# A change to a kernel

A Trainium2 kernel in raw Bass. Each change is traced through the code before it is run; then its result is given, and at the end why.

## The inputs

From the reference program:

~~~python
D_MODEL = 2048
BATCH = 1
SEQ = 256
DEPTH = 1
GLA_HEADS = 4
GLA_DK = D_MODEL // 2 // GLA_HEADS
GLA_DV = D_MODEL // GLA_HEADS
GLA_KEY_WIDTH = GLA_HEADS * GLA_DK
GLA_VAL_WIDTH = GLA_HEADS * GLA_DV
GLA_LOW_RANK = 16
GLA_TAU = 16.0
GLA_CHUNK = 64
GLA_NORM_EPS = 1e-5
LRU_WIDTH = D_MODEL
LRU_BLOCKS = 8
LRU_BLOCK = LRU_WIDTH // LRU_BLOCKS
LRU_C = 8.0
CONV_WIDTH = 4
D_FF = -(-8 * D_MODEL // (3 * 256)) * 256
N_BRANCHES = 2
DEEPNORM_ALPHA = (2 * DEPTH) ** 0.25
DEEPNORM_BETA = (8 * DEPTH) ** -0.25
LN_EPS = 1e-5
SPLIT_SIZES = (GLA_KEY_WIDTH, GLA_KEY_WIDTH, GLA_VAL_WIDTH, GLA_VAL_WIDTH, GLA_LOW_RANK,
               LRU_WIDTH, LRU_WIDTH, N_BRANCHES * D_MODEL)
SPLIT_POINTS = [sum(SPLIT_SIZES[:i + 1]) for i in range(len(SPLIT_SIZES) - 1)]
IN_COLS = sum(SPLIT_SIZES)
kernel_name = "hybrid_gla_rglru_deepnorm"
~~~

The reference program's inputs, by name, type and shape:

~~~text
x: float32 [1, 256, 2048]
w_in: float32 [1, 2048, 14352]
gla_w_alpha: float32 [1, 16, 1024]
gla_b_alpha: float32 [1, 1024]
gla_norm_g: float32 [1, 512]
gla_w_o: float32 [1, 2048, 2048]
conv_w: float32 [1, 4, 2048]
conv_b: float32 [1, 2048]
lru_w_a: float32 [1, 8, 256, 256]
lru_b_a: float32 [1, 2048]
lru_w_x: float32 [1, 8, 256, 256]
lru_b_x: float32 [1, 2048]
lru_lambda: float32 [1, 2048]
rnn_w_o: float32 [1, 2048, 2048]
w_out: float32 [1, 2048, 2048]
ln1_g: float32 [1, 2048]
ln1_b: float32 [1, 2048]
w_gate_up: float32 [1, 2048, 11264]
w_down: float32 [1, 5632, 2048]
ln2_g: float32 [1, 2048]
ln2_b: float32 [1, 2048]
~~~

## The kernel

This version passes the check below. Parts that the changes do not touch are left out, as marked.

~~~python
from contextlib import ExitStack
import numpy as np
import concourse.bass as bass
# ... lines 4 to 9 stand in the diff
D = 2048
T = 256
TT = T // P
KT = D // P
HEADS = 4
DK = 256
# ... lines 16 to 18 left out
RANK = 16
TAU = 16.0
LRU_C = 8.0
CONV = 4
FF = 5632
# ... lines 24 to 33 left out
RING = 4
SLOTS = 8
GROUP = 256
N_RX, N_LG, N_HEAD, N_B, N_A, N_OUT, N_FFN, N_DOWN = 4, 1, 16, 8, 8, 4, FF // GROUP, FF // P // 4
# ... lines 38 to 41 left out
I_A = I_B + N_B
I_OUT = I_A + N_A
# ... lines 44 to 47 left out
G_HEAD = G_RX + 2 * N_RX
G_B = G_HEAD + 6 * HEADS
G_A = G_B + 2 * N_B
G_FFN = G_A + 2 * N_A
G_END = G_FFN + 2 * N_FFN
PAR = {}
_at = 0
for _name, _n in (("conv_w", CONV * KT), ("conv_b", KT), ("b_a", KT), ("b_x", KT), ("lambda", KT),
                  ("b_alpha", HEADS * DK // P), ("norm_g", DV // P), ("ln1_g", KT), ("ln1_b", KT)):
    PAR[_name] = _at
    _at += _n
N_PAR = _at
FREE = 1
LOG1P_TERMS = 9
class Steps:
    def __init__(self, eng, sem, trip=0, per=0):
        self.eng, self.sem, self.base, self.n, self.per = eng, sem, trip * per, 0, per
    def step(self, instruction):
        instruction.then_inc(self.sem, 1)
        self.n += 1
    def wait(self):
        self.eng.wait_ge(self.sem, self.base + self.n)
    def end(self):
        assert self.n == self.per, (self.n, self.per)
def build(nc, x, w_in, w_alpha, w_o, lru_w, rnn_o, w_out, w_gu, w_down, params, ln1_g, ln1_b, ln2_g, ln2_b, out):
    with ExitStack() as ctx:
        def sb(name, shape, dt=F32, stack=ctx):
            return stack.enter_context(nc.sbuf_tensor(name, shape, dt))
        def sem(name):
            return ctx.enter_context(nc.semaphore(name))
        raw = sb("raw", [P, RING, PIECE])
        w_hi = sb("w_hi", [P, RING, PIECE], F32R)
        w_lo = sb("w_lo", [P, RING, PIECE], F32R)
        x_t = sb("x_t", [P, KT, 2 * T], F32R)
# ... lines 82 to 87 stand in the diff
            lr_raw = sb("lr_raw", [P, KT, P], stack=st)
            lr_hi = sb("lr_hi", [P, KT, P], F32R, stack=st)
            lr_lo = sb("lr_lo", [P, KT, P], F32R, stack=st)
            x_in = sb("x_in", [P, TT, D], stack=st)
        with ExitStack() as st:
            gates_pre = sb("gates_pre", [P, KT, 2 * T], stack=st)
        with ExitStack() as st:
            h_ff = sb("h_ff", [P, FF // P, T], stack=st)
            tok_g1 = sb("tok_g1", [P, D], stack=st)
            tok_b1 = sb("tok_b1", [P, D], stack=st)
        o_t = sb("o_t", [P, KT, 2 * T], F32R)
        b_t = sb("b_t", [P, KT, 2 * T], F32R)
        with ExitStack() as st:
            merged = sb("merged", [P, KT, T], stack=st)
            yb = sb("yb", [P, 2, T], stack=st)
            stage = sb("stage", [P, 4, 2 * T], F32R, stack=st)
            res = sb("res", [P, TT, D], stack=st)
            ln_t = sb("ln_t", [P, 2, 4, P], stack=st)
            stats = sb("stats", [P, TT, 4, 6], stack=st)
            mv = sb("mv", [P, TT, 4], stack=st)
        with ExitStack() as st:
            rx_pad = sb("rx_pad", [P, 2, 2, T + CONV - 1], stack=st)
# ... lines 110 to 127 stand in the diff
        e_pos = sb("e_pos", [P, 2, T])
        e_neg = sb("e_neg", [P, 2, T])
        qk_dec = sb("qk_dec", [P, 2, 2, T])
        k_end = sb("k_end", [P, 2, T])
        k_end_t = sb("k_end_t", [P, TT, DK])
# ... lines 133 to 135 left out
        o_sq = ri[:, :, :].rearrange("p a (b t) -> p a b t", b=4)
        o_g = qk_dec[:, :, :, :].rearrange("p a b t -> p (a b) t")
        raw_landed = [sem(f"raw_landed{s}") for s in range(RING)]
# ... lines 139 to 145 stand in the diff
        lam_exp = sem("lam_exp")
        dve_pro, dve_rx, dve_head, dve_ln = sem("dve_pro"), sem("dve_rx"), sem("dve_head"), sem("dve_ln")
        lam_pre = sem("lam_pre")
# ... lines 149 to 157 stand in the diff
        v_out, chunk_done, state_ready, o_done = sem("v_out"), sem("chunk_done"), sem("state_ready"), sem("o_done")
        sq_ready, ms_done, og_ready, og_hi, og_lo = (
            sem("sq_ready"), sem("ms_done"), sem("og_ready"), sem("og_hi"), sem("og_lo"))
        act_ready, b_ready, b_hi, b_lo = sem("act_ready"), sem("b_ready"), sem("b_hi"), sem("b_lo")
        gated, merged_ready, ff_ready = sem("gated"), sem("merged_ready"), sem("ff_ready")
        stage_hi, stage_ready = sem("stage_hi"), sem("stage_ready")
        res_landed, tok_landed, z_ready, mv_ready, z_norm = (
            sem("res_landed"), sem("tok_landed"), sem("z_ready"), sem("mv_ready"), sem("z_norm"))
        ln_turned, ln_out, ln_hi, ln_lo = sem("ln_turned"), sem("ln_out"), sem("ln_hi"), sem("ln_lo")
# ... lines 167 to 172 stand in the diff
            return par[:, bass.ds(PAR[name] + i, n)]
        block = ctx.enter_context(nc.Block())
        @block.sync
        def _(sp):
            w_in_v = w_in.rearrange("(k p) c -> p k c", p=P)
            for c in range(4):
                sp.dma_start(x_in[:, :, c * 512:(c + 1) * 512],
                             x[:, c * 512:(c + 1) * 512].rearrange("(t p) d -> p t d", p=P)).then_inc(x_landed[c], 16)
            sp.dma_start(par[:, :], params).then_inc(par_landed, 16)
            def load(it, p, source, first=False):
                if not first:
                    sp.wait_ge(lo_ready, SLOTS * it + p - RING + 1)
# ... lines 185 to 188 left out
                sp.dma_start(dst, source).then_inc(raw_landed[s], 16)
            def columns(w, it, half, col, first=False):
                for q in range(4):
                    load(it, 4 * half + q, w[:, 4 * q:4 * q + 4, bass.ds(col, GROUP)], first)
# ... lines 193 to 199 stand in the diff
                columns(w_in_v, j + I_RX, 1, rx(j, 1))
            for p in range(SLOTS):
                load(I_LG, p, lru_w[p])
            w_v = w_in.rearrange("(q k p) c -> q p k c", p=P, k=2)
            with sp.Fori(0, HEADS) as j:
                it = 4 * j + I_HEAD
                columns(w_in_v, it, 0, COL_Q + DK * j)
                columns(w_in_v, it, 1, COL_K + DK * j)
                for p in range(SLOTS):
                    load(it + 1, p, w_v[p, :, :, bass.ds(COL_V + DV * j, DV)])
                columns(w_in_v, it + 2, 0, COL_G + DV * j)
                columns(w_in_v, it + 2, 1, COL_G + DV * j + GROUP)
                columns(w_in_v, it + 3, 0, COL_RY + 2 * GROUP * j)
# ... lines 213 to 225 stand in the diff
                    load(j + I_OUT, p, w_rows[bass.ds(4 * j + p // 2, 1), p % 2].rearrange("a p c -> (a p) c"))
            w_gu_v = w_gu.rearrange("(k p) c -> p k c", p=P)
            with sp.Fori(0, N_FFN) as j:
                columns(w_gu_v, j + I_FFN, 0, GROUP * j)
                columns(w_gu_v, j + I_FFN, 1, FF + GROUP * j)
            w_rows2 = w_down.rearrange("(k p) (h c) -> k h p c", p=P, c=PIECE)
            with sp.Fori(0, N_DOWN) as j:
                for p in range(SLOTS):
                    load(j + I_DOWN, p, w_rows2[bass.ds(4 * j + p // 2, 1), p % 2].rearrange("a p c -> (a p) c"))
            sp.wait_ge(pool_res, TT)
            sp.dma_start(tok_g1[:, :], ln2_g.to_broadcast([P, D])).then_inc(ln2_landed, 16)
            sp.dma_start(tok_b1[:, :], ln2_b.to_broadcast([P, D])).then_inc(ln2_landed, 16)
            for tt in range(TT):
                for ready, part in ((out_ready, slice(0, LN_DVE)), (out_ready_pool, slice(LN_DVE, D))):
                    sp.wait_ge(ready, tt + 1)
                    sp.dma_start(out[tt * P:(tt + 1) * P, part], res[:, tt, part]).then_inc(stored, 16)
            sp.wait_ge(stored, 16 * 2 * TT)
        @block.tensor
        def _(pe):
            def mm(o, w, m, start, stop):
                return nc.tensor.matmul(o, w, m, start=start, stop=stop)
            def arrived(it, p):
                pe.wait_ge(lo_ready, SLOTS * it + p + 1)
# ... lines 249 to 264 left out
            def group(it, half, moving, g, after=()):
                if g is not None:
                    pe.wait_ge(group_read, g - 1)
                for q in range(4):
                    piece(it, 4 * half + q, moving, 2 * half)
                    if q < len(after) and after[q]:
                        after[q]()
# ... lines 272 to 303 left out
            for p in range(SLOTS):
                arrived(I_LG, p)
                s, base = p % RING, 4 * (p % 2)
                if p == 0:
                    pe.wait_ge(group_read, G_HEAD)
                if p == 1:
                    pe.wait_ge(lr_ready, 1)
                if p >= 2:
                    pe.wait_ge(lg_read, p - 1)
                pe.wait_ge(conv_lo, FREE + p + 1)
                for kt in range(2):
                    for g in range(4):
                        w = slice(kt * 512 + g * P, kt * 512 + (g + 1) * P)
                        last = tile_product(base + g, w_hi[:, s, w], w_lo[:, s, w], b_t[:, 2 * p + kt, :],
                                            kt == 0, kt == 1)
                last.then_inc(piece_done, 1)
            pe.wait_ge(lg_read, SLOTS)
# ... lines 321 to 327 stand in the diff
                    r.then_inc(alpha_done, 1)
                def keys_and_scores():
                    pe.wait_ge(dec_ready, FREE + 3 * j + 3)
                    pe.wait_ge(alpha_out, j + 1)
                    for tt in range(TT):
                        for c in range(2):
                            nc.tensor.transpose(psum[:, 4, tt * DK + c * P:tt * DK + (c + 1) * P],
# ... lines 335 to 342 left out
                def chunk(n):
# ... lines 344 to 349 left out
                    else:
                        pe.wait_ge(state_ready, FREE + 3 * j + n)
# ... lines 352 to 362 left out
                def mean_square():
# ... lines 364 to 368 left out
                group(it, 0, x_t, g, (alpha,))
                group(it, 1, x_t, g + 1)
                for p in range(SLOTS):
                    arrived(it + 1, p)
                    if p == 0:
                        pe.wait_ge(og_ready, FREE + 2 * j)
                    for i in range(2):
# ... lines 376 to 392 stand in the diff
                    if p % 2 == 0:
                        pe.wait_ge(stage_ready, done + p // 2 + 1)
                    r = token_tile(p, 0, stage[:, p // 2, :], lambda tt, n: 4 * tt + 2 * (p % 2) + n, 2,
                                   first_it and p < 2, last_it and p >= SLOTS - 2)
                    r.then_inc(piece_done, 1)
            pe.wait_ge(group_read, G_FFN)
            token_major(I_OUT, 0, False, True)
# ... lines 400 to 414 left out
            pe.wait_ge(group_read, G_END)
# ... lines 416 to 420 left out
        def _(act):
            A = nc.scalar.activation
            def split(it, p, ahead=RING):
                s = p % RING
                if ahead:
                    act.wait_ge(piece_done, SLOTS * it + p + 1)
                act.wait_ge(raw_landed[s], 32 * it + 16 * ((p + ahead) // RING + 1))
                A(w_hi[:, s, :], raw[:, s, :], ACT.Copy).then_inc(hi_ready, 1)
# ... lines 429 to 437 left out
            act.wait_ge(lrw_landed, 16)
            A(lr_hi[:, :, :], lr_raw[:, :, :], ACT.Copy).then_inc(lr_hi_ready, 1)
            act.wait_ge(lam_pre, 1)
            A(lamt[:, 1, :], lamt[:, 0, :], ACT.Exp, scale=-1.0).then_inc(lam_exp, 1)
            with act.Fori(0, N_RX) as j:
                for p in range(SLOTS):
                    split(j + I_RX, p)
                    if p % 4 == 3:
                        half = p // 4
                        copy_corr(half)
                        act.wait_ge(group_read, 2 * j + half + 1)
                        act.wait_ge(conv_lo, FREE + 2 * j + half)
                        for c in range(2):
                            t = 4 * j + 2 * half + c
                            r = A(conv_y[:, c, :], rx_pad[:, half, c, 0:T], ACT.Identity,
                                  bias=pcol("conv_b", t), scale=pcol("conv_w", t))
                            r.then_inc(tap0, 1)
                    if p in (5, 7):
                        half = p // 7
                        act.wait_ge(conv_out, 2 * j + half + 1)
                        A(b_t[:, bass.ds(4 * j + 2 * half, 2), 0:T], conv_y[:, :, :], ACT.Copy).then_inc(conv_hi, 1)
            act.wait_ge(lr_done, 1)
            A(corr[0:RANK, 0, :], psum[0:RANK, 4, T:2 * T], ACT.Copy).then_inc(lr_corr, 1)
            for p in range(SLOTS):
                split(I_LG, p)
                if p == 0:
                    act.wait_ge(lr_ready, 1)
                act.wait_ge(lg_read, p)
# ... lines 466 to 508 stand in the diff
                        A(e_neg[:, :, :], bc[:, :, :], ACT.Exp, scale=-1.0 / TAU).then_inc(e_neg_ready, 1)
                    if p == 1:
# ... lines 511 to 527 stand in the diff
                    if p % 4 == 3:
                        half = p // 4
                        copy_corr(half)
                        act.wait_ge(group_read, 6 * j + G_HEAD + 3 + half)
                        if half == 0:
# ... lines 533 to 569 stand in the diff
            def token_major(it, j, source, last_it):
                for p in range(SLOTS):
                    if not (last_it and p >= SLOTS - RING and source is h_ff):
                        split(it, p)
                    if p % 2 == 1 and not last_it:
                        m = p // 2
                        act.wait_ge(piece_done, SLOTS * it + p + 1)
# ... lines 577 to 580 left out
            for tt in range(TT):
                act.wait_ge(ln_inv, tt + 1)
                A(mv[:, tt, 2:3], mv[:, tt, 2:3], ACT.Sqrt).then_inc(ln_root, 1)
                act.wait_ge(mv_ready, tt + 1)
                A(res[:, tt, :], res[:, tt, :], ACT.Identity, bias=mv[:, tt, 3:4], scale=mv[:, tt, 2:3])\
                    .then_inc(z_norm, 1)
            for n in range(8):
# ... lines 588 to 593 stand in the diff
                    if p == 3:
                        copy_corr(0)
                        act.wait_ge(group_read, 2 * j + G_FFN + 1)
                        act.wait_ge(ff_ready, FREE + j)
                        A(yb[:, :, :], gsum[:, :, :], ACT.Silu).then_inc(act_ready, 1)
                    if p == 7:
                        copy_corr(1)
            act.wait_ge(ff_ready, FREE + N_FFN)
# ... lines 602 to 606 left out
            for tt in range(TT):
                act.wait_ge(ln_inv, TT + tt + 1)
                A(mv[:, tt, 2:3], mv[:, tt, 2:3], ACT.Sqrt).then_inc(ln_root, 1)
# ... lines 610 to 613 left out
        def _(dve):
            tt_op, ts_op, stt = nc.vector.tensor_tensor, nc.vector.tensor_scalar, nc.vector.scalar_tensor_tensor
            def split(it, p, ahead=RING):
                s = p % RING
                dve.wait_ge(hi_ready, SLOTS * it + p + ahead + 1)
                tt_op(w_lo[:, s, :], raw[:, s, :], w_hi[:, s, :].bitcast(F32), ALU.subtract).then_inc(lo_ready, 1)
            def group_sum(to, half, g):
                dve.wait_ge(corr_out, g + 1)
# ... lines 622 to 628 stand in the diff
            pro.step(nc.vector.memset(one_col[:, :], 1.0))
            for q in range(KT // 2):
                dve.wait_ge(x_hi_out, q + 1)
                tt_op(x_t[:, 2 * q:2 * q + 2, T:2 * T], psum[:, q, :].rearrange("p (k t) -> p k t", k=2),
                      x_t[:, 2 * q:2 * q + 2, 0:T].bitcast(F32), ALU.subtract).then_inc(x_lo_out, 1)
# ... lines 634 to 636 left out
            tt_op(lr_lo[:, :, :], lr_raw[:, :, :], lr_hi[:, :, :].bitcast(F32), ALU.subtract).then_inc(lr_lo_ready, 1)
            dve.wait_ge(par_landed, 16)
            lam = pcol("lambda", 0, KT)
            stt(lamt[:, 0, :], lam, -1.0, lam, ALU.mult, ALU.max).then_inc(lam_pre, 1)
# ... lines 641 to 643 left out
            pro.wait()
            pro.step(nc.vector.reciprocal(s_, s_))
            pro.wait()
            pro.step(tt_op(s_, s_, y, ALU.mult))
            pro.wait()
            pro.step(tt_op(z_, s_, s_, ALU.mult))
            pro.step(nc.vector.memset(acc, 1.0 / (2 * LOG1P_TERMS - 1)))
            for n in range(LOG1P_TERMS - 2, -1, -1):
                pro.wait()
                pro.step(tt_op(acc, acc, z_, ALU.mult))
                pro.wait()
                pro.step(ts_op(acc, acc, 1.0 / (2 * n + 1), None, ALU.add))
            pro.wait()
            pro.step(tt_op(acc, acc, s_, ALU.mult))
            pro.step(ts_op(y, lam, -1.0, 0.0, ALU.mult, ALU.max))
            pro.wait()
            pro.step(ts_op(y, y, -LRU_C, None, ALU.mult))
            pro.wait()
            pro.step(stt(acc, acc, -2.0 * LRU_C, y, ALU.mult, ALU.add))
            pro.wait()
            per = 2 * 2 * (CONV - 2)
            with dve.Fori(0, N_RX) as j:
                own = Steps(dve, dve_rx, j, per)
                for p in range(SLOTS):
                    split(j + I_RX, p)
                    if p % 4 == 3:
# ... lines 670 to 672 left out
                        tt_op(rx_pad[:, half, :, CONV - 1:], psum[:, 2 * half:2 * half + 2, 0:T],
                              corr[:, 2 * half:2 * half + 2, :], ALU.add).then_inc(group_read, 1)
                        for k in range(1, CONV):
                            if k == 1:
                                dve.wait_ge(tap0, 2 * b + 2)
                            else:
                                own.wait()
# ... lines 680 to 692 left out
            tt_op(lr_t[:, :], psum[0:RANK, 4, 0:T], corr[0:RANK, 0, :], ALU.add).then_inc(lr_ready, 1)
            for p in range(SLOTS):
                split(I_LG, p)
                dve.wait_ge(lg_corr, p + 1)
                for g, name in enumerate(("b_a", "b_x")):
                    for c in range(2):
                        t = 2 * p + c
# ... lines 700 to 729 stand in the diff
                        dve.wait_ge(dec_ready, FREE + 3 * j)
                        for c in range(2):
                            own.step(ts_op(e_pos[:, c, :], psum[:, 4, c * T:(c + 1) * T], pcol("b_alpha", 2 * j + c), None,
                                           ALU.add))
                        own.wait()
                        stt(e_neg[:, :, :], e_pos[:, :, :], -1.0, e_pos[:, :, :], ALU.mult, ALU.max).then_inc(alpha_out, 1)
                    if p == 2:
# ... lines 737 to 742 stand in the diff
                        dve.wait_ge(mask_ready, 1)
                        dve.wait_ge(k_diff, FREE + j)
# ... lines 745 to 758 stand in the diff
                        dve.wait_ge(e_pos_ready, j + 1)
                        dve.wait_ge(group_read, g + 2)
                        dve.wait_ge(og_lo, FREE + j)
                        stt(qk_dec[:, 0, :, :], q_h[:, :, :], DK ** -0.5, e_pos[:, :, :], ALU.mult, ALU.mult)\
                            .then_inc(dec_ready, 1)
                        dve.wait_ge(e_neg_ready, j + 1)
                        tt_op(qk_dec[:, 1, :, :], k_h[:, :, :], e_neg[:, :, :], ALU.mult).then_inc(dec_ready, 1)
# ... lines 766 to 777 stand in the diff
                        dve.wait_ge(state_ready, FREE + 3 * j + n)
                        for c in range(2):
                            if n == 0:
                                r = nc.vector.tensor_copy(state[:, c, :], psum[:, 6 + c, :])
                            else:
                                at = n * CHUNK + CHUNK - 1
# ... lines 784 to 805 stand in the diff
                                      rstd[:, tt:tt + 1, :].to_broadcast([P, 4, P]), ALU.mult)
                            r.then_inc(o_done, 1)
                        dve.wait_ge(o_done, FREE + 2 * j + 2)
                        dve.wait_ge(act_ready, 4 * j + 2)
                        for b in range(4):
# ... lines 811 to 817 stand in the diff
                            .then_inc(og_lo, 1)
                    if p % 4 == 3:
                        half = p // 4
                        dve.wait_ge(act_ready, 4 * j + 2 + half)
# ... lines 822 to 828 stand in the diff
                        tile = bass.ds(4 * j + 2 * half, 2)
                        tt_op(b_t[:, tile, T:2 * T], gsum[:, :, :], b_t[:, tile, 0:T].bitcast(F32), ALU.subtract)\
                            .then_inc(b_lo, 1)
                own.end()
            dve.wait_ge(b_lo, FREE + 2 * HEADS)
            for k, base in enumerate((I_B, I_A)):
                gb = G_B + 2 * k * N_B
                with dve.Fori(0, N_B) as j:
                    for p in range(SLOTS):
# ... lines 838 to 846 stand in the diff
                            if k == 0:
                                tt_op(to, gsum[:, :, :], yb[:, :, :], ALU.mult).then_inc(merged_ready, 1)
                            else:
                                tt_op(yb[:, :, :], gsum[:, :, :], yb[:, :, :], ALU.mult).then_inc(gated, 1)
                                dve.wait_ge(gated, j + 1)
                                tt_op(to, to, yb[:, :, :], ALU.add).then_inc(merged_ready, 1)
# ... lines 853 to 864 left out
            def norm_stats(n, tt, end):
                own = Steps(dve, dve_ln)
                own.n = n
                for b in range(4):
                    dve.wait_ge(piece_done, SLOTS * end - 1 + b // 2)
# ... lines 870 to 874 left out
                    own.wait()
                    own.step(nc.vector.bn_stats(stats[:, tt, b, :], z))
                own.wait()
                own.step(nc.vector.bn_aggr(mv[:, tt, 0:2], stats[:, tt, :, :].rearrange("p b s -> p (b s)")))
                own.wait()
# ... lines 880 to 911 left out
            with dve.Fori(0, N_FFN) as j:
                for p in range(SLOTS):
                    split(j + I_FFN, p)
                    if p == 3:
                        dve.wait_ge(ff_ready, FREE + j)
                        group_sum(gsum[:, :, :], 0, 2 * j + G_FFN)
                    if p == 7:
                        dve.wait_ge(act_ready, j + 4 * HEADS + 2 * N_B + 1)
                        group_sum(gsum[:, :, :], 1, 2 * j + G_FFN + 1)
                        dve.wait_ge(group_read, 2 * j + G_FFN + 2)
                        tt_op(h_ff[:, bass.ds(2 * j, 2), :], gsum[:, :, :], yb[:, :, :], ALU.mult)\
                            .then_inc(ff_ready, 1)
            dve.wait_ge(ff_ready, FREE + N_FFN)
# ... lines 925 to 934 left out
            for tt in range(TT):
                dve.wait_ge(z_norm, TT + tt + 1)
                o = res[:, tt, 0:LN_DVE]
                tt_op(o, o, tok_g1[:, 0:LN_DVE], ALU.mult).then_inc(scaled, 1)
                dve.wait_ge(scaled, tt + 1)
                tt_op(o, o, tok_b1[:, 0:LN_DVE], ALU.add).then_inc(out_ready, 1)
        @block.gpsimd
        def _(pool):
            pool.memset(ident[:, :], 0.0).then_inc(pool_set, 1)
            pool.memset(ones_dv[:, :], 1.0 / DV).then_inc(consts, 1)
            pool.memset(chunk_mask[:, :], 1.0).then_inc(pool_set, 1)
            pool.wait_ge(pool_set, 2)
# ... lines 947 to 957 stand in the diff
                    pool.affine_select(out=s, in_=s, compare_op=ALU.is_ge, fill=0.0, base=0,
                                       pattern=[[0, TT], [1, CHUNK]], channel_multiplier=-1).then_inc(sc_masked, 1)
            pool.wait_ge(tok_landed, 32)
            pool.wait_ge(ln_turned, 8)
            for tt in range(TT):
                z = res[:, tt, :]
                pool.tensor_tensor(z, z, tok_g1[:, :], ALU.mult).then_inc(res_step, 1)
                pool.wait_ge(res_step, 2 * tt + 1)
                pool.tensor_tensor(z, z, tok_b1[:, :], ALU.add).then_inc(res_step, 1)
                pool.wait_ge(res_step, 2 * tt + 2)
                pool.tensor_scalar(z, z, ALPHA, None, ALU.mult).then_inc(pool_res, 1)
            pool.wait_ge(ln2_landed, 32)
            for tt in range(TT):
                pool.wait_ge(z_norm, TT + tt + 1)
                o = res[:, tt, LN_DVE:D]
                pool.tensor_tensor(o, o, tok_g1[:, LN_DVE:D], ALU.mult).then_inc(res_step, 1)
                pool.wait_ge(res_step, 2 * TT + tt + 1)
                pool.tensor_tensor(o, o, tok_b1[:, LN_DVE:D], ALU.add).then_inc(out_ready_pool, 1)
# ... lines 976 to 1000 left out
~~~

## The check

Each version is built for the chip and then run in the instruction-level simulator with its race detector on. The run must end, and the outputs must be finite and agree with the reference within bounds. A version can fail by a data race, a semaphore race, a deadlock, NaN or inf, wrong values, a read of memory that it has not written, or a refusal by the build. The simulator fills memory that was never written with NaN and refuses most reads of bytes that still belong to an earlier tile.

## Change 1, to the kernel above

~~~diff
--- before.py
+++ after.py
@@ -4,6 +4,7 @@
 from concourse import mybir
 F32 = mybir.dt.float32
 F32R = mybir.dt.float32r
+BF16 = mybir.dt.bfloat16
 ALU = mybir.AluOpType
 ACT = mybir.ActivationFunctionType
 P = 128
@@ -82,6 +83,8 @@
         par = sb("par", [P, N_PAR])
         ident = sb("ident", [P, P])
         corr = sb("corr", [P, 4, T])
+        one_col = sb("one_col", [P, 1])
+        scratch = sb("scratch", [P, 2])
         gsum = sb("gsum", [P, 2, T])
         psum = ctx.enter_context(nc.psum_tensor("psum", [P, 8, 2 * T], F32))
         with ExitStack() as st:
@@ -110,18 +113,16 @@
             conv_y = sb("conv_y", [P, 2, T], stack=st)
         v_h = sb("v_h", [P, TT, DV])
         state = sb("state", [P, 2, DV])
-        alpha_w = sb("alpha_w", [RANK, HEADS * DK])
         alpha_cur = sb("alpha_cur", [RANK, DK])
         lr_t = sb("lr_t", [RANK, T])
         lru_c = sb("lru_c", [P, KT])
         lamt = sb("lamt", [P, 4, KT])
         ri = sb("ri", [P, 2, 2 * T])
-        lru_a = sb("lru_a", [P, 2, T])
-        lru_m = sb("lru_m", [P, 2, T])
+        lru_a = sb("lru_a", [P, 4, T])
+        lru_m = sb("lru_m", [P, 4, T])
         h_lru = sb("h_lru", [P, 4, T])
         ones_dv = sb("ones_dv", [P, P])
-        one_col = sb("one_col", [P, 1])
-        chunk_mask = sb("chunk_mask", [P, 2 * T])
+        chunk_mask = sb("chunk_mask", [P, 2 * T], BF16)
         q_h = sb("q_h", [P, 2, T])
         k_h = sb("k_h", [P, 2, T])
         bc = sb("bc", [P, 2, T])
@@ -139,7 +140,7 @@
         hi_ready, lo_ready, piece_done = sem("hi_ready"), sem("lo_ready"), sem("piece_done")
         corr_out, group_read = sem("corr_out"), sem("group_read")
         x_landed = [sem(f"x_landed{c}") for c in range(4)]
-        par_landed, lrw_landed, alphaw_landed = sem("par_landed"), sem("lrw_landed"), sem("alphaw_landed")
+        par_landed, lrw_landed, alpha_landed = sem("par_landed"), sem("lrw_landed"), sem("alpha_landed")
         consts, x_turned, x_hi_out, x_lo_out = sem("consts"), sem("x_turned"), sem("x_hi_out"), sem("x_lo_out")
         lr_hi_ready, lr_lo_ready, lr_done, lr_corr, lr_ready = (
             sem("lr_hi_ready"), sem("lr_lo_ready"), sem("lr_done"), sem("lr_corr"), sem("lr_ready"))
@@ -149,9 +150,10 @@
         conv_out, conv_hi, conv_lo = sem("conv_out"), sem("conv_hi"), sem("conv_lo")
         tap0 = sem("tap0")
         lg_corr, lg_read = sem("lg_corr"), sem("lg_read")
-        alpha_staged, alpha_done, alpha_out, ls_exp, ls_ln, bc_ready = (
-            sem("alpha_staged"), sem("alpha_done"), sem("alpha_out"), sem("ls_exp"), sem("ls_ln"), sem("bc_ready"))
-        gates_sig, decay_exp, decay_sq, h_ready = sem("gates_sig"), sem("decay_exp"), sem("decay_sq"), sem("h_ready")
+        alpha_done, alpha_out, ls_exp, ls_ln, bc_ready = (
+            sem("alpha_done"), sem("alpha_out"), sem("ls_exp"), sem("ls_ln"), sem("bc_ready"))
+        gates_e, gates_ready, ix_ready = sem("gates_e"), sem("gates_ready"), sem("ix_ready")
+        decay_exp, decay_sq, h_ready = sem("decay_exp"), sem("decay_sq"), sem("h_ready")
         e_pos_ready, e_neg_ready, k_diff, e_end_ready, dec_ready = (
             sem("e_pos_ready"), sem("e_neg_ready"), sem("k_diff"), sem("e_end_ready"), sem("dec_ready"))
         kt_done, kt_out, sc_out, sc_masked = sem("kt_done"), sem("kt_out"), sem("sc_out"), sem("sc_masked")
@@ -167,6 +169,7 @@
         pool_res, res_step, ln2_landed = sem("pool_res"), sem("res_step"), sem("ln2_landed")
         scaled, out_ready, out_ready_pool, stored = sem("scaled"), sem("out_ready"), sem("out_ready_pool"), sem("stored")
         gap_ready, gap_root, rms_inv, rms_root = sem("gap_ready"), sem("gap_root"), sem("rms_inv"), sem("rms_root")
+        table_ready = sem("table_ready")
         ln_inv, ln_root = sem("ln_inv"), sem("ln_root")
         pool_set, mask_ready = sem("pool_set"), sem("mask_ready")
         def pcol(name, i, n=1):
@@ -193,7 +196,6 @@
             rx = lambda j, half: COL_RX + 2 * GROUP * j + GROUP * half
             columns(w_in_v, 0, 0, rx(0, 0), first=True)
             sp.dma_start(lr_raw[:, :, :], w_in_v[:, :, COL_LR:COL_LR + P]).then_inc(lrw_landed, 16)
-            sp.dma_start(alpha_w[:, :], w_alpha).then_inc(alphaw_landed, 16)
             columns(w_in_v, 0, 1, rx(0, 1))
             with sp.Fori(1, N_RX) as j:
                 columns(w_in_v, j + I_RX, 0, rx(j, 0))
@@ -213,13 +215,9 @@
                 columns(w_in_v, it + 3, 1, COL_RY + 2 * GROUP * j + GROUP)
             for base, n, w, col in ((I_B, N_B, rnn_o, COL_GB), (I_A, N_A, w_o, COL_GA)):
                 w = w.rearrange("(k p) c -> p k c", p=P)
-                with sp.Fori(0, n) as j:
-                    columns(w, j + base, 0, GROUP * j)
-                    columns(w_in_v, j + base, 1, col + GROUP * j)
-            sp.wait_ge(piece_done, SLOTS * I_OUT)
-            sp.dma_start(res[:, :, :], x.rearrange("(t p) d -> p t d", p=P)).then_inc(res_landed, 16)
-            sp.dma_start(tok_g1[:, :], ln1_g.to_broadcast([P, D])).then_inc(tok_landed, 16)
-            sp.dma_start(tok_b1[:, :], ln1_b.to_broadcast([P, D])).then_inc(tok_landed, 16)
+                with sp.Fori(base, base + n) as it:
+                    columns(w_in_v, it, 0, GROUP * it + (col - GROUP * base))
+                    columns(w, it, 1, GROUP * it - GROUP * base)
             w_rows = w_out.rearrange("(k p) (h c) -> k h p c", p=P, c=PIECE)
             with sp.Fori(0, N_OUT) as j:
                 for p in range(SLOTS):
@@ -321,7 +319,7 @@
             with pe.Fori(0, HEADS) as j:
                 it, g = 4 * j + I_HEAD, 6 * j + G_HEAD
                 def alpha():
-                    pe.wait_ge(alpha_staged, j + 1)
+                    pe.wait_ge(alpha_landed, 16 * j + 16)
                     pe.wait_ge(o_done, FREE + 2 * j)
                     for c in range(2):
                         r = mm(psum[:, 4, c * T:(c + 1) * T], alpha_cur[:, c * P:(c + 1) * P], lr_t[:, :], True, True)
@@ -376,17 +374,17 @@
                         r = token_tile(p, i * DV, x_t[:, 2 * p + i, :], lambda tt, n: 6 + tt, 1,
                                        p == 0 and i == 0, p == SLOTS - 1 and i == 1)
                     r.then_inc(piece_done, 1)
-                    if p == 5:
+                    if p == 4:
                         keys_and_scores()
                 group(it + 2, 0, x_t, g + 2, (None, lambda: chunk(0), None, lambda: chunk(1)))
                 group(it + 2, 1, x_t, g + 3, (None, lambda: chunk(2), None, lambda: chunk(3)))
-                group(it + 3, 0, x_t, g + 4, (None, None, mean_square))
+                group(it + 3, 0, x_t, g + 4, (None, mean_square))
                 group(it + 3, 1, x_t, g + 5)
-            pe.wait_ge(b_lo, FREE + 2 * HEADS)
             for base, gb, n, act in ((I_B, G_B, N_B, b_t), (I_A, G_A, N_A, o_t)):
                 with pe.Fori(0, n) as j:
-                    group(j + base, 0, act, 2 * j + gb)
-                    group(j + base, 1, x_t, 2 * j + gb + 1)
+                    group(j + base, 0, x_t, 2 * j + gb)
+                    pe.wait_ge(b_lo, FREE + 2 * HEADS)
+                    group(j + base, 1, act, 2 * j + gb + 1)
             def token_major(it, done, last_it, first_it):
                 for p in range(SLOTS):
                     arrived(it, p)
@@ -466,43 +464,42 @@
                 A(corr[:, :, :], psum[:, 4 * (p % 2):4 * (p % 2) + 4, T:2 * T], ACT.Copy).then_inc(lg_corr, 1)
             with act.Fori(0, HEADS) as j:
                 it = 4 * j + I_HEAD
-                def gates(m):
-                    t = 4 * j + 2 * m
+                def gates_exp(m):
                     act.wait_ge(lg_read, SLOTS)
                     if m == 0:
                         act.wait_ge(ms_done, FREE + j)
                     else:
-                        act.wait_ge(h_ready, FREE + 2 * j + 1)
-                    A(ri[:, :, :], gates_pre[:, bass.ds(t, 2), :], ACT.Sigmoid).then_inc(gates_sig, 1)
+                        act.wait_ge(ix_ready, 2 * j + 1)
+                    A(ri[:, :, :], gates_pre[:, bass.ds(4 * j + 2 * m, 2), :], ACT.Exp, scale=-1.0)\
+                        .then_inc(gates_e, 1)
                 def decays(m):
-                    act.wait_ge(gates_sig, 2 * j + m + 1)
-                    act.wait_ge(h_ready, FREE + 2 * j + m)
+                    act.wait_ge(gates_ready, 2 * j + m + 1)
+                    act.wait_ge(h_ready, FREE + j)
                     for f, to in ((ACT.Exp, lru_a), (ACT.Tanh, lru_m)):
                         for c in range(2):
                             scale = lru_c[:, bass.ds(4 * j + 2 * m + c, 1)]
-                            A(to[:, c, :], ri[:, c, 0:T], f, scale=scale).then_inc(decay_exp, 1)
+                            A(to[:, 2 * m + c, :], ri[:, c, 0:T], f, scale=scale).then_inc(decay_exp, 1)
                     act.wait_ge(decay_exp, 8 * j + 4 * m + 4)
-                    A(ri[:, :, 0:T], lru_a[:, :, :], ACT.Square).then_inc(decay_sq, 1)
-                def gap_sqrt(m):
-                    act.wait_ge(gap_ready, 2 * j + m + 1)
-                    A(lru_m[:, :, :], lru_m[:, :, :], ACT.Sqrt, scale=-1.0).then_inc(gap_root, 1)
+                    A(ri[:, :, 0:T], lru_a[:, 2 * m:2 * m + 2, :], ACT.Square).then_inc(decay_sq, 1)
                 for p in range(SLOTS):
                     split(it, p)
                     if p == 0:
-                        gates(0)
+                        gates_exp(0)
                     if p == 1:
                         decays(0)
                     if p == 2:
                         act.wait_ge(alpha_out, j + 1)
                         A(e_neg[:, :, :], e_neg[:, :, :], ACT.Exp, scale=-1.0).then_inc(ls_exp, 1)
-                        act.wait_ge(ls_exp, j + 1)
-                        A(e_neg[:, :, :], e_neg[:, :, :], ACT.Ln, bias=one_col[:, 0:1]).then_inc(ls_ln, 1)
                     if p % 4 == 3:
                         copy_corr(p // 4)
                     if p == 3:
-                        gap_sqrt(0)
-                for p in range(SLOTS):
-                    split(it + 1, p)
+                        gates_exp(1)
+                    if p == 5:
+                        decays(1)
+                    if p == 6:
+                        act.wait_ge(ls_exp, j + 1)
+                        A(e_neg[:, :, :], e_neg[:, :, :], ACT.Ln, bias=one_col[:, 0:1]).then_inc(ls_ln, 1)
+                for p in range(SLOTS):
                     if p == 0:
                         act.wait_ge(bc_ready, j + 1)
                         A(e_pos[:, :, :], bc[:, :, :], ACT.Exp, scale=1.0 / TAU).then_inc(e_pos_ready, 1)
@@ -511,17 +508,16 @@
                         act.wait_ge(k_diff, FREE + j + 1)
                         A(k_end[:, :, :], k_end[:, :, :], ACT.Exp, scale=-1.0 / TAU).then_inc(e_end_ready, 1)
                     if p == 3:
-                        gates(1)
-                    if p == 4:
-                        decays(1)
+                        act.wait_ge(gap_ready, 2 * j + 2)
+                        A(lru_m[:, :, :], lru_m[:, :, :], ACT.Sqrt, scale=-1.0).then_inc(gap_root, 1)
+                    split(it + 1, p)
                     if p == 6:
-                        gap_sqrt(1)
-                    if p == 7:
                         act.wait_ge(kt_done, j + 1)
                         A(scores[:, :, :], psum[:, 5, 0:2 * CHUNK].rearrange("p (t i) -> p t i", t=TT), ACT.Copy)\
                             .then_inc(sc_out, 1)
                         A(k_end_t[:, :, :], psum[:, 4, :].rearrange("p (t c) -> p t c", t=TT), ACT.Copy)\
                             .then_inc(kt_out, 1)
+                    if p == 7:
                         A(v_h[:, :, :], psum[:, 6:8, :], ACT.Copy).then_inc(v_out, 1)
                 for p in range(SLOTS):
                     split(it + 2, p)
@@ -533,37 +529,42 @@
                             act.wait_ge(og_ready, FREE + 2 * j)
                         A(silu_g[:, 2 * half:2 * half + 2, :], gsum[:, :, :], ACT.Silu).then_inc(act_ready, 1)
                 for p in range(SLOTS):
-                    if p == 6:
+                    if p == 5:
                         act.wait_ge(og_ready, FREE + 2 * j + 2)
                     split(it + 3, p)
                     if p == 0:
                         act.wait_ge(chunk_done, 4 * j + 4)
-                        act.wait_ge(h_ready, FREE + 2 * j + 2)
+                        act.wait_ge(h_ready, FREE + j + 1)
                         A(o_sq, psum[:, 4:6, :].rearrange("p t (b i) -> p t b i", b=4), ACT.Square).then_inc(sq_ready, 1)
-                    if p == 4:
+                    if p == 2:
                         act.wait_ge(rms_inv, j + 1)
                         A(rstd[:, :, :], rstd[:, :, :], ACT.Sqrt).then_inc(rms_root, 1)
-                    if p == 6:
+                    if p == 5:
                         A(o_t[:, bass.ds(4 * j, 4), 0:T], o_g, ACT.Copy).then_inc(og_hi, 1)
                     if p % 4 == 3:
                         half = p // 4
                         copy_corr(half)
                         act.wait_ge(group_read, 6 * j + G_HEAD + 5 + half)
                         A(gsum[:, :, :], gsum[:, :, :], ACT.Gelu_apprx_tanh).then_inc(act_ready, 1)
-                        act.wait_ge(b_ready, 2 * j + half + 1)
+                        act.wait_ge(b_ready, FREE + 2 * j + half + 1)
                         A(b_t[:, bass.ds(4 * j + 2 * half, 2), 0:T], gsum[:, :, :], ACT.Copy).then_inc(b_hi, 1)
             def stage_tile(m, source):
                 A(stage[:, m, 0:T], source, ACT.Copy).then_inc(stage_hi, 1)
+            A(scratch[:, 0:1], one_col[:, :], ACT.Sigmoid).then_inc(table_ready, 1)
             for k, base in enumerate((I_B, I_A)):
                 with act.Fori(0, N_B) as j:
                     for p in range(SLOTS):
                         split(j + base, p)
                         if p == 3:
                             copy_corr(0)
+                            act.wait_ge(group_read, 2 * j + G_B + 2 * k * N_B + 1)
+                            A(gsum[:, :, :], gsum[:, :, :], ACT.Sigmoid).then_inc(act_ready, 1)
                         if p == 7:
                             copy_corr(1)
-                            act.wait_ge(group_read, 2 * j + G_B + 2 * k * N_B + 2)
-                            A(gsum[:, :, :], gsum[:, :, :], ACT.Sigmoid).then_inc(act_ready, 1)
+            act.wait_ge(piece_done, SLOTS * I_OUT)
+            act.dma_start(res[:, :, :], x.rearrange("(t p) d -> p t d", p=P)).then_inc(res_landed, 16)
+            act.dma_start(tok_g1[:, :], ln1_g.to_broadcast([P, D])).then_inc(tok_landed, 16)
+            act.dma_start(tok_b1[:, :], ln1_b.to_broadcast([P, D])).then_inc(tok_landed, 16)
             act.wait_ge(merged_ready, FREE + 2 * N_B)
             for m in range(4):
                 stage_tile(m, merged[:, m, :])
@@ -588,6 +589,7 @@
                 tt, b = n // 4, n % 4
                 act.wait_ge(ln_out, n + 1)
                 A(x_t[:, 4 * b:4 * b + 4, tt * P:(tt + 1) * P], ln_t[:, n % 2, :, :], ACT.Copy).then_inc(ln_hi, 1)
+            A(scratch[:, 1:2], scratch[:, 0:1], ACT.Silu).then_inc(table_ready, 1)
             with act.Fori(0, N_FFN) as j:
                 for p in range(SLOTS):
                     split(j + I_FFN, p)
@@ -622,7 +624,7 @@
                 tt_op(to, psum[:, 2 * half:2 * half + 2, 0:T], corr[:, 2 * half:2 * half + 2, :], ALU.add)\
                     .then_inc(group_read, 1)
             for free in (state_ready, dec_ready, k_diff, o_done, og_ready, h_ready, b_lo, conv_lo, merged_ready,
-                         ff_ready, og_lo):
+                         ff_ready, og_lo, b_ready):
                 dve.sem_inc(free, FREE)
             pro = Steps(dve, dve_pro)
             pro.step(nc.vector.memset(rx_pad[:, :, :, 0:CONV - 1], 0.0))
@@ -700,30 +702,38 @@
                         r = stt(gates_pre[:, t, g * T:(g + 1) * T], psum[:, 4 * (p % 2) + 2 * g + c, 0:T],
                                 pcol(name, t), corr[:, 2 * g + c, :], ALU.add, ALU.add)
                 r.then_inc(lg_read, 1)
-            per = 2 * 3 + 2 + 1 + 1
+            per = 2 + 2 + 1 + 2 + 1 + 1
             with dve.Fori(0, HEADS) as j:
                 it, g = 4 * j + I_HEAD, 6 * j + G_HEAD
                 own = Steps(dve, dve_head, j, per)
+                def sigmoid(m):
+                    dve.wait_ge(gates_e, 2 * j + m + 1)
+                    own.step(ts_op(ri[:, :, :], ri[:, :, :], 1.0, None, ALU.add))
+                    own.wait()
+                    nc.vector.reciprocal(ri[:, :, :], ri[:, :, :]).then_inc(gates_ready, 1)
                 def lru_input(m):
-                    tile = bass.ds(4 * j + 2 * m, 2)
+                    tile, two = bass.ds(4 * j + 2 * m, 2), slice(2 * m, 2 * m + 2)
                     dve.wait_ge(decay_sq, 2 * j + m + 1)
-                    stt(lru_m[:, :, :], ri[:, :, 0:T], 1.0, lru_m[:, :, :], ALU.add, ALU.mult).then_inc(gap_ready, 1)
-                    dve.wait_ge(b_lo if m == 0 else h_ready, FREE + 2 * j + m)
-                    own.step(tt_op(gsum[:, :, :], b_t[:, tile, 0:T].bitcast(F32), b_t[:, tile, T:2 * T].bitcast(F32),
+                    stt(lru_m[:, two, :], ri[:, :, 0:T], 1.0, lru_m[:, two, :], ALU.add, ALU.mult)\
+                        .then_inc(gap_ready, 1)
+                    dve.wait_ge(b_ready, FREE + 2 * j)
+                    own.step(tt_op(h_lru[:, two, :], b_t[:, tile, 0:T].bitcast(F32), b_t[:, tile, T:2 * T].bitcast(F32),
                                    ALU.add))
                     own.wait()
-                    own.step(tt_op(gsum[:, :, :], gsum[:, :, :], ri[:, :, T:2 * T], ALU.mult))
-                def lru_scan(m):
-                    dve.wait_ge(gap_root, 2 * j + m + 1)
+                    tt_op(h_lru[:, two, :], h_lru[:, two, :], ri[:, :, T:2 * T], ALU.mult).then_inc(ix_ready, 1)
+                def lru_scan():
+                    dve.wait_ge(gap_root, j + 1)
+                    dve.wait_ge(ix_ready, 2 * j + 2)
+                    own.step(tt_op(h_lru[:, :, :], h_lru[:, :, :], lru_m[:, :, :], ALU.mult))
                     own.wait()
-                    own.step(tt_op(gsum[:, :, :], gsum[:, :, :], lru_m[:, :, :], ALU.mult))
-                    own.wait()
-                    for c in range(2):
-                        r = nc.vector.tensor_tensor_scan(h_lru[:, 2 * m + c, :], lru_a[:, c, :], gsum[:, c, :], 0.0,
+                    for c in range(4):
+                        r = nc.vector.tensor_tensor_scan(h_lru[:, c, :], lru_a[:, c, :], h_lru[:, c, :], 0.0,
                                                          ALU.mult, ALU.add)
                     r.then_inc(h_ready, 1)
                 for p in range(SLOTS):
                     split(it, p)
+                    if p == 0:
+                        sigmoid(0)
                     if p == 1:
                         dve.wait_ge(alpha_done, j + 1)
                         dve.wait_ge(state_ready, FREE + 3 * j)
@@ -737,6 +747,11 @@
                         lru_input(0)
                     if p == 3:
                         group_sum(q_h[:, :, :], 0, g)
+                        sigmoid(1)
+                    if p == 6:
+                        lru_input(1)
+                    if p == 7:
+                        group_sum(k_h[:, :, :], 1, g + 1)
                         dve.wait_ge(ls_ln, j + 1)
                         own.step(stt(e_pos[:, :, :], e_pos[:, :, :], 0.0, e_neg[:, :, :], ALU.min, ALU.subtract))
                         own.wait()
@@ -745,14 +760,10 @@
                         nc.vector.tensor_tensor_scan(bc[:, :, :].rearrange("p c t -> p (c t)"), chunk_mask[:, :],
                                                      e_pos[:, :, :].rearrange("p c t -> p (c t)"), 0.0,
                                                      ALU.mult, ALU.add).then_inc(bc_ready, 1)
-                    if p == 4:
-                        lru_scan(0)
                         dve.wait_ge(bc_ready, j + 1)
                         v = lambda t: t[:, :, :].rearrange("p c (n t) -> p (c n) t", t=CHUNK)
                         tt_op(v(k_end), v(bc), v(bc)[:, :, CHUNK - 1:CHUNK].to_broadcast([P, 2 * NCHUNK, CHUNK]),
                               ALU.subtract).then_inc(k_diff, 1)
-                    if p == 7:
-                        group_sum(k_h[:, :, :], 1, g + 1)
                 for p in range(SLOTS):
                     split(it + 1, p)
                     if p == 1:
@@ -766,12 +777,9 @@
                     if p == 2:
                         dve.wait_ge(e_end_ready, j + 1)
                         tt_op(k_end[:, :, :], k_h[:, :, :], k_end[:, :, :], ALU.mult).then_inc(dec_ready, 1)
-                    if p == 5:
-                        lru_input(1)
-                    if p == 7:
-                        lru_scan(1)
-                for p in range(SLOTS):
-                    split(it + 2, p)
+                    if p == 4:
+                        lru_scan()
+                for p in range(SLOTS):
                     if p in (2, 4, 6):
                         n = p // 2 - 1
                         dve.wait_ge(chunk_done, 4 * j + n + 1)
@@ -784,22 +792,23 @@
                                 r = stt(state[:, c, :], state[:, c, :], e_pos[:, c, at:at + 1], psum[:, 6 + c, :],
                                         ALU.mult, ALU.add)
                         r.then_inc(state_ready, 1)
+                    split(it + 2, p)
                     if p % 4 == 3:
                         half = p // 4
                         if half == 0:
-                            dve.wait_ge(h_ready, FREE + 2 * j + 2)
+                            dve.wait_ge(b_lo, FREE + 2 * j)
                         else:
                             dve.wait_ge(act_ready, 4 * j + 1)
                         group_sum(gsum[:, :, :], half, g + 2 + half)
                 for p in range(SLOTS):
                     split(it + 3, p)
-                    if p == 3:
+                    if p == 2:
                         dve.wait_ge(ms_done, FREE + j + 1)
                         own.step(ts_op(rstd[:, :, :], psum[:, 6, 0:T].rearrange("p (t i) -> p t i", t=TT), EPS, None,
                                        ALU.add))
                         own.wait()
                         nc.vector.reciprocal(rstd[:, :, :], rstd[:, :, :]).then_inc(rms_inv, 1)
-                    if p == 5:
+                    if p == 4:
                         dve.wait_ge(rms_root, j + 1)
                         for tt in range(TT):
                             r = tt_op(o_g[:, :, tt * P:(tt + 1) * P], psum[:, 4 + tt, :].rearrange("p (b i) -> p b i", b=4),
@@ -811,7 +820,7 @@
                             r = stt(o_g[:, b, :], o_g[:, b, :], pcol("norm_g", b), silu_g[:, b, :], ALU.mult, ALU.mult)
                             if b % 2:
                                 r.then_inc(og_ready, 1)
-                    if p == 7:
+                    if p == 6:
                         dve.wait_ge(og_hi, j + 1)
                         tile = bass.ds(4 * j, 4)
                         tt_op(o_t[:, tile, T:2 * T], o_g, o_t[:, tile, 0:T].bitcast(F32), ALU.subtract)\
@@ -822,7 +831,7 @@
                         dve.wait_ge(b_lo, FREE + 2 * j + half)
                         group_sum(gsum[:, :, :], half, g + 4 + half)
                         dve.wait_ge(act_ready, 4 * j + 3 + half)
-                        dve.wait_ge(h_ready, FREE + 2 * j + 2)
+                        dve.wait_ge(h_ready, FREE + j + 1)
                         tt_op(gsum[:, :, :], gsum[:, :, :], h_lru[:, 2 * half:2 * half + 2, :], ALU.mult)\
                             .then_inc(b_ready, 1)
                         dve.wait_ge(b_hi, 2 * j + half + 1)
@@ -838,9 +847,9 @@
                         split(j + base, p)
                         if p == 3:
                             dve.wait_ge(merged_ready, FREE + j + k * N_B)
-                            group_sum(yb[:, :, :], 0, 2 * j + gb)
+                            group_sum(gsum[:, :, :], 0, 2 * j + gb)
                         if p == 7:
-                            group_sum(gsum[:, :, :], 1, 2 * j + gb + 1)
+                            group_sum(yb[:, :, :], 1, 2 * j + gb + 1)
                             dve.wait_ge(group_read, 2 * j + gb + 2)
                             dve.wait_ge(act_ready, j + 4 * HEADS + k * N_B + 1)
                             to = merged[:, bass.ds(2 * j, 2), :]
@@ -947,11 +956,10 @@
             pool.affine_select(out=ident[:, :], in_=ident[:, :], compare_op=ALU.not_equal, fill=1.0, base=0,
                                pattern=[[-1, P]], channel_multiplier=1).then_inc(consts, 1)
             pool.memset(chunk_mask[:, :].rearrange("p (n t) -> p n t", t=CHUNK)[:, :, 0:1], 0.0).then_inc(mask_ready, 1)
-            pool.wait_ge(alphaw_landed, 16)
             for j in range(HEADS):
-                if j:
+                if j > 0:
                     pool.wait_ge(alpha_done, j)
-                pool.tensor_copy(alpha_cur[:, :], alpha_w[:, DK * j:DK * (j + 1)]).then_inc(alpha_staged, 1)
+                pool.dma_start(alpha_cur[:, :], w_alpha[:, DK * j:DK * (j + 1)]).then_inc(alpha_landed, 16)
                 pool.wait_ge(sc_out, j + 1)
                 for half in range(2):
                     s = scores[CHUNK * half:CHUNK * (half + 1), :, :]
~~~

### Trace

1. The hunks, in order.
 - `BF16` is defined. `one_col` moves up and `scratch [P,2]` joins it, ahead of the nested stacks.
 - `alpha_w` goes, `lru_a` and `lru_m` grow to `[P,4,T]`, and `chunk_mask` becomes bf16.
 - Semaphores: `alpha_landed`, `gates_e`, `gates_ready`, `ix_ready`, `table_ready` come in; `alphaw_landed`, `alpha_staged`, `gates_sig` leave.
 - SP: the `alpha_w` load goes, the B/A columns swap halves and index by `it`, and the `res`/`tok` loads leave.
 - PE: waits on `alpha_landed`, runs `keys_and_scores` at p 4 and `mean_square` one piece earlier, and takes gate groups first with `b_lo` between.
 - ACT: Exp replaces Sigmoid for the gates, one Sqrt covers four tiles, copies move, dummy activations and three DMAs are added.
 - DVE: `b_ready` gets FREE, and there are `sigmoid`, a new `lru_input`, one `lru_scan`, moved steps, and swapped `gsum`/`yb`.
 - Pool: loads `alpha_cur` by DMA.

2. Space: `alpha_w` frees 4096 bytes per partition. `lru_a` and `lru_m` add 2048 each, `chunk_mask` saves 1024, `scratch` adds 8 before padding. Growth is not the danger.

3. Overlays: a closed stack gives its bytes to later names, so `merged`, `yb`, `stage` and `res` may share bytes with `v_h`, `state`, `ri`, `lru_a` and others. Could the dummy activation read an overwritten `one_col`? It is now allocated in `ctx` before those stacks, as is `scratch`, so neither overlaps them. By sizes, `rx_pad` and `conv_y` take 4144+2048 bytes while `alpha_cur` starts after `v_h` and `state`, at 8192. The early Pool DMA therefore misses the convolution buffers. `yb` may lie on `lru_a`, whose last DVE scan precedes the B phase on DVE.

4. `alpha_cur`, j=0: Pool issues the DMA and PE waits `alpha_landed` 16. For j=1 Pool first does `pool.wait_ge(alpha_done, j)`, so both head-0 matmuls have read it; the count then goes to 32. At j=3 it is 64. Only one DMA is in flight on this semaphore, so the Trainium skill's warning about two DMAs sharing one does not apply. A DMA into SBUF from Pool's queue is legal.

5. Gates, j=0. ACT p 0 writes `ri` by Exp (`gates_e` 1). DVE p 0 waits 1, adds 1.0, does `own.wait()`, then the reciprocal (`gates_ready` 1). ACT p 1 runs Exp and Tanh, waits `decay_exp` 4, and Square gives `decay_sq` 1. DVE p 2 runs `lru_input(0)` (`gap_ready` 1, `ix_ready` 1). ACT p 3 overwrites `ri` after `ix_ready` 1. Is the gap read of `ri` complete by then? The Trainium skill gives VectorE a strict FIFO, and a held wait for the following `own.wait()` stands between; the later multiplication's completion is taken to cover the earlier instruction, as one `r.then_inc` covers a loop elsewhere. DVE p 3 waits `gates_e` 2, ACT p 5 waits `gates_ready` 2, DVE p 6 waits `decay_sq` 2. No cycle: each producer is earlier in its own stream, and DVE's `split(it,p)` needs only ACT's `split(it,p)`.

6. Slices across heads. `h_ready` now rises once per head, from 1. `decays` at j=1 waits 2, after head 0's scans, so `lru_a` and `lru_m` are free. `lru_input` waits `b_ready` FREE+2j, 3 at j=1, after both products that read `h_lru`. At j=3 it is 7. ACT's own wait, `FREE + 2 * j + half + 1`, takes the new offset. `o_sq` aliases `ri`, and ACT waits `h_ready` FREE+j+1 before writing it; the next `gates_exp(0)` waits `ms_done`.

7. `lru_scan`: ACT's Sqrt waits `gap_ready` 2j+2 at it+1 p 3, before `split(it+1,3)`. DVE at p 4 waits `gap_root` j+1, and both `ix_ready` counts, multiplies, does `own.wait()`, and scans four tiles with output equal to the second input. Each element is read at its own position, so an ascending scan is sound. `bf16` ones and zeros are exact in the other scan, and its output `bc` stays fp32.

8. `per`: sigmoid 2, alpha 2, e_pos 1, `lru_input` 2, `lru_scan` 1, rstd 1 make 9; the new constant `2 + 2 + 1 + 2 + 1 + 1` is 9.

9. Could moved waits deadlock? ACT waits `bc_ready` before `split(it+1,0)`. DVE makes it at p 7 of `it`, needing `ls_ln` (ACT p 6) and `copy_corr(1)` (ACT p 7), both earlier. `keys_and_scores` after piece 4 needs `dec_ready` three times, ending at DVE p 2, fed by ACT p 1. Piece 4 needs DVE's `split(it+1,0)`, since splits run four ahead. ACT waits `kt_done` at p 6, after pieces 0 to 6.

10. State updates now precede `split(it+2,p)`. At p 2 DVE waits `chunk(0)`, which follows piece 1; DVE has split through piece 5. At p 4 `chunk(1)` follows piece 3, with splits through 7. At p 6 `chunk(2)` follows piece 5, and splits reach into the next item. Closed.

11. Output norm: `sq_ready` at ACT p 0; mean square after piece 1; DVE p 2 reciprocal; ACT p 2 Sqrt; DVE p 4 products; ACT p 5 waits `og_ready` before `split(it+3,5)`, but DVE p 4 needs only `split(it+3,4)`. DVE p 6 waits `og_hi` from ACT p 5. Bank 6 was last read by the third state update, which `chunk(3)` awaits through `state_ready`.

12. B and A: `it` starts at base, so `GROUP * it - GROUP * base` is 0, then 256, up to 1792; the gate column is `col` at the first trip. SP's half 0 is the gate weight and PE's half 0 is `x_t`; they match. `gsum` takes group 2j, ACT waits `group_read` for it and applies Sigmoid, and `yb` takes group 2j+1. DVE waits `act_ready` before the product. `merged_ready` at p 3 covers both previous readers. PE's b_lo 9 follows `og_lo` on DVE, so `o_t` is ready too.

13. ACT's `res` and `tok` DMAs keep the `piece_done` wait, already met by its last split. SP continuing sooner is held by `lo_ready` in `load`. Does `scratch[:, 0:1]` reach Silu with no direct wait? Later ACT splits feed DVE, PE and `piece_done`, which ACT waits before Silu; that chain orders it.

14. No fault survives. The riskiest new access is the Exp at p 3 over `ri`, closed by `act.wait_ge(ix_ready, 2 * j + 1)`. What remains is the in-place scan and mixed-dtype scan at the builder, on which the Trainium skill does not say. The forecast is a pass.

Verdict before the run: it passes the check (chance of passing: 80 in 100).

### Result

The version produced NaN or inf.

~~~text
NonfiniteError: dt.float32@gates_pre_set:R[Activation_tmp_3584][[8192, 128], [1, 1024]]_acted has 47575 nonfinite elements, 36.296844482421875%
~~~

## Trying a fix

The message names an activation reading `gates_pre`: 128 partitions by 1024 elements, which is the two-tile slice `gates_exp` reads. Its result, marked `_acted`, has 47575 nonfinite values of 131072, the 36.3 percent stated. The old `ACT.Sigmoid` on the same slice was bounded. The change put `ACT.Exp, scale=-1.0` there, and in fp32 exp(-x) overflows once x is below about -88.7. The later add and reciprocal would turn inf into 0, but the inf already fails the check. Step 5 traced only counts. Likely the drawn pre-activations are that large. A repair can bound x from below before the Exp. A clamp at -80 keeps exp near 5.5e34 and its reciprocal near 1.8e-35, both normal. Done once after the last gate tile is written, it leaves the head loop's counts alone. The other new Exp, on `e_neg`, takes minus an absolute value and cannot overflow.

~~~diff
--- before.py
+++ after.py
@@ -466,5 +466,5 @@
                 it = 4 * j + I_HEAD
                 def gates_exp(m):
-                    act.wait_ge(lg_read, SLOTS)
+                    act.wait_ge(lg_read, SLOTS + 1)
                     if m == 0:
                         act.wait_ge(ms_done, FREE + j)
@@ -703,4 +703,6 @@
                                 pcol(name, t), corr[:, 2 * g + c, :], ALU.add, ALU.add)
                 r.then_inc(lg_read, 1)
+            dve.wait_ge(lg_read, SLOTS)
+            ts_op(gates_pre[:, :, :], gates_pre[:, :, :], -80.0, None, ALU.max).then_inc(lg_read, 1)
             per = 2 + 2 + 1 + 2 + 1 + 1
             with dve.Fori(0, HEADS) as j:
~~~

Every gate input is at least -80 when ACT reads it, since ACT now waits for the ninth `lg_read`. That increment follows a DVE wait for the eight others, so the PE and ACT waits for lower counts stay sound. A gate of 1.8e-35 in place of a smaller one cannot move the result visibly. DVE's clamp depends only on its own earlier work, so it adds no cycle. A second fault in the reordered schedule is the main remaining risk. Chance of passing: 77 in 100.

The patched version passed the check.

The pass bears out that the overflow is gone and the clamp cures it; the patched version was not run on a chip. "The other new Exp" is wrong: the Exp on `e_neg` stood before the change. "Step 5 traced only counts" is too: it also argued the order of the reads of `ri`. No part of the change is given up, but head 0's first DVE split now follows the clamp.

## Why change 1 failed

The deciding rule is the fp32 range together with the check's demand that intermediate values be finite: ln(3.4e38) is about 88.72, and nothing limited the pre-activation. Before the change the built-in Sigmoid, bounded for any input, protected these lines. Chip behaviour was not run: under IEEE arithmetic 1/(1+inf) would be 0, the right limit for the gate, so harm on a chip stays open.

The trace in hindsight. Step 5 was wrong by omission. It followed "ACT p 0 writes `ri` by Exp (`gates_e` 1). DVE p 0 waits 1, adds 1.0" through its semaphores, and never asked what values Exp can produce. Step 1 had even noted that Exp replaces Sigmoid. Equivalence of 1/(1+exp(-z)) with a bounded sigmoid was assumed over the whole fp32 range.

The printed code gave the warning: the alpha path feeds its Exp with the negative of an absolute value, `stt(e_neg[:, :, :], e_pos[:, :, :], -1.0, e_pos[:, :, :], ALU.mult, ALU.max)` before `scale=-1.0`, so it cannot overflow, while the new gate Exp had no such guard. The input magnitudes are not printed, so the share of overflowing elements could not be computed, but the risk could be named.

Step 14's "No fault survives" and its forecast of a pass were false: it called the Exp at p 3 the riskiest new access but judged only its ordering, and put the remaining risk on the two scans.

To carry over. When a change rebuilds a bounded function from an exponential, check that the exponent stays below about 88.7 in fp32. For a built-in Sigmoid replaced by an explicit `Exp` with scale -1, an add and a reciprocal, the input must stay above about -88.7; the intermediate value can overflow even where the final value would be finite.
